# A change to a kernel

A Trainium2 kernel in Tile. Each change is traced through the code before it is run; then its result is given, and at the end why.

## The inputs

From the reference program:

~~~python
D_MODEL = 1024
BATCH = 1
SEQ = 256
DEPTH = 2
CTX_LEN = 256
GRID_W = 64
MLA_HEADS = 8
MLA_NOPE = 64
MLA_ROPE = 32
MLA_V = 64
MLA_QK = MLA_NOPE + MLA_ROPE
Q_LORA = 768
KV_LORA = 256
NA_HEADS = 8
NA_DIM = 64
NA_KH = 8
NA_KW = 16
D_FF = 4 * D_MODEL
N_BRANCH = 2
ROPE_BASE = 10000.0
ROPE_PAIRS = MLA_ROPE // 4
EPS = 1e-6
Q_BLOCK = 128
OFF_CQ = N_BRANCH * D_MODEL
OFF_CKV = OFF_CQ + Q_LORA
OFF_KR = OFF_CKV + KV_LORA
OFF_NA = OFF_KR + MLA_ROPE
IN_COLS = OFF_NA + 3 * NA_HEADS * NA_DIM
N_MEM = 256
GROUP_WIDTH = 512
D_MIX = 4 * GROUP_WIDTH
NORM_EPS = 1e-6
RET_HEADS = 4
RET_HEAD_DIM = 128
RET_CHUNK = 128
SSD_HEADS = 8
SSD_HEAD_DIM = 64
SSD_GROUPS = 2
SSD_STATE = 128
SSD_CONV = 4
SSD_CHUNK = 128
SSD_BC = SSD_GROUPS * SSD_STATE
SSD_CONV_DIM = GROUP_WIDTH + 2 * SSD_BC
SSD_NORM_GROUP = GROUP_WIDTH // SSD_GROUPS
DT_MIN = 1e-3
DT_MAX = 1e-1
A_INIT_MIN = 1.0
A_INIT_MAX = 16.0
SB_HEADS = 4
SB_HEAD_DIM = 128
SB_BLOCK = 128
MEM_HEADS = 4
MEM_HEAD_DIM = 128
def setup_inputs(seed=0):
    out = dict(first_inputs(seed))
    for name, value in second_inputs(seed + 1).items():
        if name != "x":
            out[name + "_2"] = value
    return out
def setup_inputs(seed=0):
    import zlib
    import numpy as np
    out = dict(_drawn_inputs(seed))
    spreads = {}
    factors = {'g_qa': 8.0,
     'g_mla_q': 8.0,
     'g_mla_k': 8.0,
     'g_na_q': 8.0,
     'g_na_k': 8.0,
     'rpb': 8.0,
     'pre_norm_g_2': 2.781,
     'post_norm_g_2': 4.782,
     'conv_b_2': 4.294,
     'd_skip_2': 200.0,
     'ssd_norm_g_2': 18.338,
     'mem_norm_g_2': 8.0}
    for name, (base, spread) in spreads.items():
        noise = np.random.default_rng([zlib.crc32(name.encode()), seed]).standard_normal(out[name].shape)
        drawn = base * np.exp(spread * noise) if base else spread * noise
        out[name] = jnp.asarray(drawn.astype(out[name].dtype))
    for name, factor in factors.items():
        out[name] = (out[name] * factor).astype(out[name].dtype)
    return out
~~~

## The kernel

This version passes the check below. Parts that the changes do not touch are left out, as marked.

~~~python
import numpy as np
import concourse.bass as bass
import concourse.tile as tile
from concourse import bacc as _bacc
from concourse import mybir
from concourse.bass_utils import run_bass_kernel_spmd
F32 = mybir.dt.float32
F32R = mybir.dt.float32r
I32 = mybir.dt.int32
AF = mybir.ActivationFunctionType
ALU = mybir.AluOpType
AX = mybir.AxisListType
PSUM = bass.MemoryType.PSUM
P = 128
EPS = 1e-6
WMAX = 1088
PC1 = 140
PC2 = 88
RSQRT_SEED = 0x5F3759DF
NEG = -1.0e30
LEAD = ((2600, 4000), (3000, 4000), (2600, 4000), (3000, 4000))
MLA_NS = (300, 420)
NA_NS = (310, 285)
class Body:
    def __init__(self, tc, a):
        self.tc, self.nc, self.a = tc, tc.nc, a
        self.n = 0
        self.fill = []
        self.bg = []
        self.credit = 0
        self.early = None
    def tl(self, pool, shape, dt, tag, bufs=None):
        self.n += 1
        kw = {} if bufs is None else {"bufs": bufs}
        return pool.tile(list(shape), dt, tag=tag, name=f"{tag}_{self.n}", **kw)
    def psum(self, tag, bufs):
        return self.tl(self.pp, [P, 512], F32, tag, bufs)
    def acc(self):
        return self.psum("acc", 3)
    def tp(self):
        return self.psum("tp", 3)
    def sc(self):
        return self.psum("s", 2)
    def mm(self, out, lhsT, rhs, start=True, stop=True):
        self.nc.tensor.matmul(out, lhsT, rhs, start=start, stop=stop)
    def mm3(self, out, a, b, start, stop):
        self.mm(out, a[0], b[1], start, False)
        self.mm(out, a[1], b[0], False, False)
        self.mm(out, a[0], b[0], False, stop)
    def tt(self, out, a, b, op):
        self.nc.vector.tensor_tensor(out, a, b, op)
    def stt(self, out, a, s, b, op0, op1):
        self.nc.vector.scalar_tensor_tensor(out, a, s, b, op0, op1)
    def ts(self, out, a, s1, s2, op0, op1=None):
        if op1 is None:
            self.nc.vector.tensor_scalar(out, a, s1, None, op0)
        else:
            self.nc.vector.tensor_scalar(out, a, s1, s2, op0, op1)
    def act(self, out, a, f, **kw):
        self.nc.scalar.activation(out, a, f, **kw)
    def copy(self, out, a):
        self.act(out, a, AF.Copy)
    def split(self, hi, lo, src):
        self.act(hi, src, AF.Copy)
        self.tt(lo, src, hi, ALU.subtract)
    def scaled(self, hi, lo, x, g):
        self.act(hi, x, AF.Identity, scale=g)
        self.stt(lo, x, g, hi, ALU.mult, ALU.subtract)
    def pair(self, pool, tag, t, bufs=None, parts=P):
        if t == 512:
            return (
                self.tl(pool, [P, 512], F32R, tag, bufs)[:parts],
                self.tl(pool, [P, 512], F32R, tag, bufs)[:parts],
            )
        x = self.tl(pool, [P, 512], F32R, tag, bufs)
        return x[:parts, 0:t], x[:parts, t : 2 * t]
    def load_w(self, src, n):
        raw = self.tl(self.wp, [P, WMAX], F32, "raw", 3)
        self.nc.sync.dma_start(raw[:, :n], src)
        hi = self.tl(self.wp, [P, WMAX], F32R, "whi", 3)
        lo = self.tl(self.wp, [P, WMAX], F32R, "wlo", 3)
        self.split(hi[:, :n], lo[:, :n], raw[:, :n])
        return hi, lo
    def hook(self, n=1):
        for _ in range(n):
            if self.fill:
                self.fill.pop(0)()
    def step(self, ns):
        self.credit += ns
        while self.credit > 0 and self.bg:
            d = next(self.bg[0], None)
            if d is None:
                self.bg.pop(0)
            else:
                self.credit -= d
    def flush(self):
        self.step(1.0e9)
        self.credit = 0
    def run(self, gen):
        for _ in gen:
            pass
    def later(self, f, *args):
        yield from f(*args)
    def weave(self, threads, depth, ns):
        threads, active = list(threads), []
        while threads or active:
            if threads and len(active) < depth:
                active.append(threads.pop(0))
            for th in list(active):
                if next(th, True):
                    active.remove(th)
                self.step(ns)
    def gemm_s(self, *args, **kw):
        self.run(self.gen_s(*args, **kw))
    def gemm_a(self, *args, **kw):
        self.run(self.gen_a(*args, **kw))
    def gen_s(self, src, kts, xs, t, evac, fill=0, m=1):
        w = self.load_w(src, len(kts) * P * m)
        w = [x[:, : len(kts) * P * m].rearrange("p (k c) -> p k c", k=len(kts)) for x in w]
        for o in range(m):
            acc = self.acc()[:, :t]
            for i, k in enumerate(kts):
                self.mm3(
                    acc,
                    (w[0][:, i, o * P : (o + 1) * P], w[1][:, i, o * P : (o + 1) * P]),
                    xs[k],
                    i == 0,
                    i == len(kts) - 1,
                )
                if i < len(kts) - 1:
                    yield 1.25 * t
            evac(o, acc)
            yield 1.25 * t
        self.hook(fill)
    def lockstep(self, evacs, kts, xs, t):
        ws, accs = [], []
        for w in self.ready:
            ws.append([x[:, : len(kts) * P].rearrange("p (k c) -> p k c", k=len(kts)) for x in w])
            accs.append(self.acc()[:, :t])
        for i, k in enumerate(kts):
            for w, acc in zip(ws, accs):
                self.mm3(acc, (w[0][:, i, :], w[1][:, i, :]), xs[k], i == 0, i == len(kts) - 1)
        for evac, acc in zip(evacs, accs):
            evac(0, acc)
    def gen_a(self, srcs, kpc, cols, xs, tiles, evac, fill=0, lock=False):
        ws = []
        for s in srcs:
            w = self.load_w(s, kpc * cols)
            ws.append([x[:, : kpc * cols].rearrange("p (k c) -> p k c", k=kpc) for x in w])
        last = len(srcs) * kpc - 1
        for i in range(0, len(tiles), 2):
            grp = tiles[i : i + 2]
            accs = [self.acc()[:, :cols] for _ in grp]
            for c, w in enumerate(ws):
                order = [(t, acc, k) for t, acc in zip(grp, accs) for k in range(kpc)]
                if lock:
                    order.sort(key=lambda x: x[2])
                for t, acc, k in order:
                    kk = c * kpc + k
                    xa = (xs[kk][0][:, t[0] : t[0] + P], xs[kk][1][:, t[0] : t[0] + P])
                    self.mm3(acc, xa, (w[0][:, k, :], w[1][:, k, :]), kk == 0, kk == last)
                    if kk == last:
                        evac(t[1], acc)
                    yield 1.25 * cols
        self.hook(fill)
    def rsqrt(self, src, shape, mul, add):
        nc, pool = self.nc, self.sp
        n = int(np.prod(shape[1:]))
        def t(dt=F32):
            x = self.tl(pool, [P, 32], dt, "rs", 10)[:, :n]
            return x.rearrange("p (a b) -> p a b", a=shape[1]) if len(shape) == 3 else x
        v, y, q, w = t(), t(), t(), t()
        self.ts(v, src, mul, add, ALU.mult, ALU.add)
# ... lines 174 to 179 left out
        self.tt(q, y, y, ALU.mult)
        self.stt(q, q, -0.5, v, ALU.mult, ALU.mult)
        self.stt(y, q, 1.5, y, ALU.add, ALU.mult)
        return y
    def tok_sum(self, s, t):
        ps = self.tp()
        for i in range(t // P):
            self.mm(ps[:, i : i + 1], s[:, i * P : (i + 1) * P], self.ones[:, 0:1])
        return ps[:, : t // P]
    def spread(self, y, nt):
        dg = self.tl(self.sp, [P, 512], F32, "tmp", 3)[:, : nt * P]
        self.tt(
            dg.rearrange("p (a b) -> p a b", a=nt),
            self.ident.unsqueeze(1).to_broadcast([P, nt, P]),
            y.unsqueeze(2).to_broadcast([P, nt, P]),
            ALU.mult,
        )
        ps = self.tp()[:, : nt * P]
        self.mm(ps, self.ones, dg)
        return ps
    def squares(self, xs, t):
        s = None
        for i, x in enumerate(xs):
            q = self.tl(self.sp, [P, 512], F32, "sq", 2)[:, :t]
            if i % 2 == 0 or i == len(xs) - 1:
                self.act(q, x, AF.Square)
            else:
                self.nc.gpsimd.tensor_tensor(q, x, x, ALU.mult)
            if s is None:
                s = q
            else:
                self.tt(s, s, q, ALU.add)
        return s
    def rms(self, xs, t, dim, lead=(0, 0), keep=None):
        s = self.squares(xs, t)
        self.step(lead[0])
        y = self.rsqrt(self.tok_sum(s, t), [P, t // P], 1.0 / dim, EPS)
        self.step(lead[1])
        r = self.spread(y, t // P)
        if keep:
            rb = self.tl(keep, [P, 512], F32, "rsb", 1)[:, :t]
            self.act(rb, r, AF.Copy)
            return rb
        self.flush()
        return r
    def raise_(self, dst, x, k, groups, new):
        hi, lo = new()
        for c0, c1, sa, _ in groups:
            self.scaled(hi[:, c0:c1], lo[:, c0:c1], x[:, c0:c1], sa[:, k : k + 1])
        dst.append((hi, lo))
    def ahead(self, srcs, xg, t, shift, out):
        ws = []
        for src in srcs:
            w = self.load_w(src, 1024)
            ws.append([x[:, :1024].rearrange("p (k c) -> p k c", k=8) for x in w])
        sh = self.tl(self.sp, [P, 8, 4], F32R, "shr", 1)
        pair = shift.rearrange("p r k -> p k r")
        self.split(sh[:, :, 0:2], sh[:, :, 2:4], pair)
        b = self.tl(self.sp, [P, 2, 2], F32, "bsh", 2)
        ps = self.tp()
        for i, w in enumerate(ws):
            for j in range(16):
                self.mm(ps[:, 4 * i : 4 * i + 4], w[j % 2][:, j // 2, :], sh[:, j // 2, :], j == 0, j == 15)
        ps = ps[:, 0:8].rearrange("p (a h b) -> p a h b", a=2, h=2)
        self.copy(b, ps[:, :, 0, :])
        self.tt(b, ps[:, :, 1, :], b, ALU.add)
        accs = [self.acc()[:, :t] for _ in srcs]
        for k in range(8):
            for w, acc in zip(ws, accs):
                self.mm3(acc, (w[0][:, k, :], w[1][:, k, :]), xg[k], k == 0, k == 7)
                yield 1.25 * t
        out.append((accs, b))
    def norm_mod(self, xs, t, groups, r, new=None):
        out = []
        for k, x in enumerate(xs):
            hi, lo = new() if new else self.pair(self.hp, "h", t, 16)
            u = self.tl(self.sp, [P, 512], F32, "tmp", 3)[:, :t]
            for c0, c1, sa, sb in groups:
                c = slice(c0, c1)
                self.stt(u[:, c], x[:, c], sa[:, k : k + 1], r[:, c], ALU.mult, ALU.mult)
                if sb is None:
                    self.split(hi[:, c], lo[:, c], u[:, c])
                else:
                    b = sb[:, k : k + 1]
                    self.act(hi[:, c], u[:, c], AF.Identity, bias=b)
                    self.stt(lo[:, c], u[:, c], b, hi[:, c], ALU.add, ALU.subtract)
            out.append((hi, lo))
        return out
    def softmax(self, s, nk, scale):
        nc = self.nc
        st = self.tl(self.sp, [P, 4], F32, "st", 8)
        nc.vector.tensor_reduce(st[:, 0:1], s[:, :nk], axis=AX.X, op=ALU.max, negate=True)
        b = st[:, 0:1]
        if not isinstance(scale, float) or scale != 1.0:
            self.ts(st[:, 3:4], b, scale, None, ALU.mult)
            b = st[:, 3:4]
        p = self.tl(self.sp, [P, 512], F32, "p", 3)[:, :nk]
        self.act(p, s[:, :nk], AF.Exp, bias=b, scale=scale, accum_out=st[:, 1:2])
        nc.vector.reciprocal(st[:, 2:3], st[:, 1:2])
        self.ts(p, p, st[:, 2:3], None, ALU.mult)
        return p
    def turn(self, p, nk, dst):
        tp = self.tp()[:, :nk]
        for j in range(nk // P):
            self.nc.tensor.transpose(tp[:, j * P : (j + 1) * P], p[:, j * P : (j + 1) * P], self.ident)
        self.copy(dst, tp.rearrange("p (a b) -> p a b", a=nk // P))
    def ada_chunk(self, l, m, kt):
        if self.early is not None:
            raw = self.tl(self.early, [P, 1024], F32, "early", 8)
        else:
            raw = self.tl(self.wp, [P, WMAX], F32, "raw", 3)
        self.nc.sync.dma_start(raw[:, :1024], self.a["w_ada"][l, m, kt])
        if kt == 0:
            self.ada_acc = self.acc()
        acc = self.ada_acc
        for g in range(4):
            self.mm(
# ... lines 297 to 302 left out
        if kt == 7:
            e = self.tl(self.sp, [P, 512], F32, "tmp", 3)[:, :256]
            self.nc.vector.tensor_copy(e, acc[:, :256])
            tp = self.tp()[:, :256]
            for b in range(2):
                self.nc.tensor.transpose(tp[:, b * P : (b + 1) * P], e[:, b * P : (b + 1) * P], self.ident)
            bias = self.col1(l, 16 + 8 * m, 8).rearrange("p (g b) -> p b g", b=2)
            for r in range(2):
                self.tt(
                    self.mods[l][:, m, r, :].rearrange("p (g b) -> p b g", b=2),
                    tp.rearrange("p (b g q) -> p b g q", b=2, g=4)[:, :, :, r],
                    bias,
                    ALU.add,
                )
    def col1(self, l, o, n):
        return self.pcol[:, l * PC1 + o : l * PC1 + o + n]
    def col2(self, l, o, n):
        b = 2 * PC1 + l * PC2 + o
        return self.pcol[:, b : b + n]
    def build(self):
        tc, nc, a = self.tc, self.nc, self.a
        with (
            tc.tile_pool(name="cp", bufs=1) as cp,
            tc.tile_pool(name="wp", bufs=3) as wp,
            tc.tile_pool(name="hp", bufs=16) as hp,
            tc.tile_pool(name="sp", bufs=2) as sp,
            tc.tile_pool(name="pp", bufs=2, space=PSUM) as pp,
            tc.tile_pool(name="dp", bufs=1, space=bass.MemoryType.DRAM) as dp,
        ):
            self.cp, self.wp, self.hp, self.sp, self.pp, self.dp = cp, wp, hp, sp, pp, dp
            kc = self.tl(cp, [P, a["kc1"].shape[1]], F32, "kc")
            nc.sync.dma_start(kc, a["kc1"])
# ... lines 335 to 340 left out
            self.sil = self.tl(cp, [P, 8, 32], F32, "sil")
            nc.vector.memset(self.sil, 0.0)
            th = self.tl(cp, [P, 8, 2], F32, "cth")
            self.act(th, cc, AF.Tanh, scale=0.5)
            self.stt(th, th, 1.0, cc, ALU.add, ALU.mult)
            self.ts(self.sil[:, :, 0:2], th, 0.5, None, ALU.mult)
            self.mods = [self.tl(cp, [P, 6, 2, 8], F32, f"mod{l}") for l in range(2)]
            self.memd = self.tl(dp, [P, 3072], F32, "memd")
            order = [(0, m, k) for m in (1, 0, 2, 4, 3, 5) for k in range(8)]
            order += [(1, m, k) for m in (1, 0, 2, 4, 3, 5) for k in range(8)]
            self.fill = [lambda o=o: self.ada_chunk(*o) for o in order]
            self.mem_y = None
            with tc.tile_pool(name="s0", bufs=1) as s0:
# ... lines 354 to 358 left out
                rr = self.tl(s0, [P, 512], F32, "r0")
                nc.vector.tensor_copy(rr, self.rms(xs, 512, 1024))
                self.hook(16)
                self.early = None
                self.norm1(0, xs, rr)
            self.attention(0)
            with tc.tile_pool(name="xp", bufs=1) as xp:
# ... lines 366 to 371 left out
                with tc.tile_pool(name="mk", bufs=1) as mk:
# ... lines 373 to 375 left out
                    self.hybrid(1, mkv)
    def memory_h(self, l, new, pairs):
        xs = new()
        for k in range(8):
# ... lines 380 to 393 left out
    def memory_k(self, l, h, kv):
        for o in range(4):
            yield from self.gen_s(
                self.a["w_memk"][l, o], range(8), h, 256,
                lambda _, acc, o=o: self.tt(kv[:, o * 256 : o * 256 + 256], acc, self.mem_r, ALU.mult),
            )
    def memory_v(self, l, h, kv):
        for g in range(2):
            def ev(t, acc, g=g):
                c = t * 512 + g * 256
                self.act(kv[:, c : c + 256], acc, AF.Identity, scale=self.mem_y[:, t : t + 1])
            yield from self.gen_a(
                [self.a["w_memv"][l, g, i] for i in range(2)], 4, 256, h, [(0, 0), (P, 1)], ev,
            )
    def norm1(self, l, xs, r):
        self.ready = [self.load_w(self.a["w_s1"][l, 6 + o], 1024) for o in range(2)]
        self.h = self.norm_mod(xs, 512, self.groups1(l), r)
    def groups1(self, l):
        mods = self.mods[l]
        ga = self.tl(self.sp, [P, 2, 8], F32, "ga", 2)
        for i in range(2):
            self.stt(ga[:, i, :], mods[:, 1, i, :], 1.0, self.col1(l, 0, 8), ALU.add, ALU.mult)
        return [(0, 256, ga[:, 1, :], mods[:, 0, 1, :]), (256, 512, ga[:, 0, :], mods[:, 0, 0, :])]
    def attention(self, l):
        tc, nc, a = self.tc, self.nc, self.a
        last = l == 1
        tq = 256 if last else 512
        q0 = 512 - tq
        qts = [2, 3] if last else [0, 1, 2, 3]
        with tc.tile_pool(name=f"at{l}", bufs=2) as ap:
            self.ap = ap
            self.na_bufs = 14 if last else 20
            kr = self.tl(ap, [P, 4, 32], F32, "kr", 1)
            na = {}
            def na_group(g):
                which = ("k", "q", "v")[g // 2]
                c0 = (g % 2) * 256
                tls = [(t * P, t) for t in (qts if which == "q" else range(4))]
                if g % 2 == 0:
                    for _, t in tls:
                        na[which, t] = self.tl(ap, [P, 512], F32, "A", self.na_bufs)
                def ev(t, acc):
                    self.copy(na[which, t][:, c0 : c0 + 256], acc[:, :256])
                    if g < 2:
                        self.copy(kr[:, t, 16 * g : 16 * g + 16], acc[:, 256:272])
                if g < 2:
                    srcs, cols = [a["w_kr"][l, g, i] for i in range(2)], 272
                else:
                    srcs, cols = [a["w_na"][l, g - 2, i] for i in range(2)], 256
                return self.gen_a(srcs, 4, cols, h, tls, ev)
            with tc.tile_pool(name=f"p1{l}", bufs=1) as p1:
                h = self.h
                hq = [(u[:, q0:], v[:, q0:]) for u, v in h]
                def lowrank(base, n, hx, t, gcol, lock=False):
                    raws, state = [], {}
                    def ev(_, acc):
                        r = self.tl(p1, [P, 512], F32, "p1", 8)[:, :t]
                        self.act(r, acc, AF.Copy)
                        q = self.tl(self.sp, [P, 512], F32, "sq", 2)[:, :t]
                        self.act(q, acc, AF.Square)
                        if "s" in state:
                            self.tt(state["s"], state["s"], q, ALU.add)
                        else:
                            state["s"] = q
                        raws.append(r)
                    m = 2 if lock else 0
                    if m:
                        self.lockstep([ev] * 2, range(8), hx, t)
                    for o in range(m, n):
                        self.gemm_s(a["w_s1"][l, base + o], range(8), hx, t, ev)
                    def finish():
                        y = self.rsqrt(self.tok_sum(state["s"], t), [P, t // P], 1.0 / (n * P), EPS)
                        rb = self.spread(y, t // P)
                        out = []
                        for k in range(n):
                            hi, lo = self.pair(ap, "A", t, self.na_bufs)
                            u = self.tl(self.sp, [P, 512], F32, "tmp", 3)[:, :t]
                            self.stt(u, raws[k], self.col1(l, gcol + k, 1), rb, ALU.mult, ALU.mult)
                            self.split(hi, lo, u)
                            out.append((hi, lo))
                        return out
# ... lines 475 to 481 left out
            y = [None] * 4
            with tc.tile_pool(name=f"ml{l}", bufs=1) as mp:
                q = self.tl(mp, [P, len(qts), 768], F32, "q")
                k = self.tl(mp, [P, 4, 768], F32, "k")
                v = self.tl(mp, [P, 4, 512], F32, "v")
                rq = self.mla_proj(l, q, k, v, kr, cq, ckv, qts, q0)
                g = self.tl(self.sp, [P, 1], F32, "gqk", 2)
                self.stt(g, self.col1(l, 72, 1), 96**-0.5, self.col1(l, 73, 1), ALU.mult, ALU.mult)
                self.bg = [self.later(na_group, i) for i in (2, 3, 4, 5)]
                threads = []
                for hp in range(4):
                    def prep(hp=hp):
                        out = []
                        for j in range(2):
                            c = slice((2 * hp + j) * 96, (2 * hp + j) * 96 + 96)
                            out.append(
                                self.qk_t(
                                    96, {t: q[:, t - qts[0], c] for t in qts},
                                    [k[:, t, c] for t in range(4)], g, qts,
                                )
                            )
                        return out, None
                    threads += self.attend(
                        y, hp, prep, [0, 0], 96, qts,
                        lambda t, j, hp=hp: v[:, t, (2 * hp + j) * 64 : (2 * hp + j) * 64 + 64],
                        lambda i, j, hp=hp: rq[:, i * 8 + 2 * hp + j : i * 8 + 2 * hp + j + 1],
                    )
                self.weave(threads, 4, MLA_NS[l])
                self.flush()
            with tc.tile_pool(name=f"th{l}", bufs=1) as thp:
                def gate(o, dst):
                    t = self.tl(thp, [P, tq], F32, "th", 16)
                    dst.append(t)
                    def ev(_, acc):
                        self.act(t, acc, AF.Tanh, scale=0.5)
                    return self.gen_s(a["w_s1"][l, o], range(8), hq, tq, ev, fill=1)
                th1, th2 = [], []
                for o in range(8):
                    self.run(gate(8 + o, th1))
                def ev1(o, acc, c=0):
                    t = th1[c * 2 + o]
                    self.stt(t, t, 1.0, acc, ALU.add, ALU.mult)
                for c in range(4):
                    self.gemm_s(
                        a["w_mla_o"][l, c], range(4), y, tq,
                        lambda o, acc, c=c: ev1(o, acc, c), m=2,
                    )
                self.na_prep(l, na, qts)
                g = self.tl(self.sp, [P, 1], F32, "gqk", 2)
                self.tt(g, self.col1(l, 74, 1), self.col1(l, 75, 1), ALU.mult)
                yn = [None] * 4
                self.bg = [self.later(gate, 16 + o, th2) for o in range(8)]
                threads = []
                for hp in range(4):
                    def prep(hp=hp):
                        c = slice(hp * P, hp * P + P)
                        qk = self.qk_t(
                            P, [na["q", t][:, c] if t in qts else None for t in range(4)],
                            [na["k", t][:, c] for t in range(4)], g, qts,
                        )
                        bias = []
                        for j in range(2):
                            b = self.tl(ap, [P, 2, 256], F32, "bias", 2)
                            nc.sync.dma_start(b, a["rpb"][l, 2 * hp + j])
                            bias.append(b)
                        return [qk, qk], bias
                    threads += self.attend(
                        yn, hp, prep, [0, 64], 64, qts,
                        lambda t, j, hp=hp: na["v", t][:, hp * P + j * 64 : hp * P + j * 64 + 64],
                    )
                self.weave(threads, 4, NA_NS[l])
                self.flush()
                m = []
                def ev2(o, acc, c=0):
                    i = c * 2 + o
                    self.stt(th2[i], th2[i], 1.0, acc, ALU.add, ALU.mult)
                    self.tt(th2[i], th2[i], th1[i], ALU.add)
                    hi, lo = self.pair(self.hp, "h", tq, 16)
                    self.split(hi, lo, th2[i])
                    m.append((hi, lo))
                for c in range(4):
                    self.gemm_s(
                        a["w_na_o"][l, c], range(4), yn, tq,
                        lambda o, acc, c=c: ev2(o, acc, c), m=2,
                    )
                self.m = m
    def mla_proj(self, l, q, k, v, kr, cq, ckv, qts, q0):
        nc, a = self.nc, self.a
        sp = self.sp
        for g in range(3):
            self.gemm_a(
                [a["w_uq"][l, g, i] for i in range(2)], 3, 256, cq,
                [(t * P - q0, t) for t in qts],
                lambda t, acc, g=g: self.copy(q[:, t - qts[0], g * 256 : g * 256 + 256], acc),
            )
        def ev(t, acc, c):
            if c == 0:
                self.copy(
                    k[:, t, :].rearrange("p (h d) -> p h d", h=8)[:, :, 0:64],
                    acc.rearrange("p (h d) -> p h d", h=8),
                )
            else:
                self.copy(v[:, t, :], acc)
        for c in range(2):
            self.gemm_a(
                [a["w_ukv"][l, c]], 2, 512, ckv, [(t * P, t) for t in range(4)],
                lambda t, acc, c=c: ev(t, acc, c),
            )
        kh4 = k.rearrange("p t (h d) -> p t h d", h=8)
        qh4 = q.rearrange("p t (h d) -> p t h d", h=8)
        nq = len(qts)
        st = self.tl(self.ap, [P, 2, 32], F32, "st2", 2)
        for i, t in enumerate(qts):
            s1 = self.tl(self.ap, [P, 768], F32, "big", 2)
            self.act(s1, q[:, i, :], AF.Square)
            nc.vector.tensor_reduce(
                st[:, 0, i * 8 : i * 8 + 8], s1.rearrange("p (h d) -> p h d", h=8), axis=AX.X, op=ALU.add
            )
        rq = self.tl(self.ap, [P, 32], F32, "rq", 1)
        nc.vector.tensor_copy(
            rq[:, : nq * 8], self.rsqrt(st[:, 0, : nq * 8], [P, nq * 8], 1.0 / 96, EPS)
        )
        tabs = []
        for o in (76, 108):
            g = self.col1(l, o, 32).rearrange("p (c d) -> p c d", c=2)
            tb = self.tl(self.ap, [P, 2, 2, 2, 16], F32, "ropeg", 2)
            for i in range(2):
                for c in range(2):
                    self.tt(
# ... lines 611 to 621 left out
        self.tt(sk, kr, kr, ALU.mult)
        nc.vector.tensor_reduce(s4, sk, axis=AX.X, op=ALU.add)
        self.rotate(kr[:, 2:4, :].unsqueeze(2), tabs[1], 1)
        self.tt(kr[:, 0:2, :], kr[:, 0:2, :], self.col1(l, 108, 32).unsqueeze(1).to_broadcast([P, 2, 32]), ALU.mult)
        for t in range(4):
            s2 = self.tl(self.ap, [P, 768], F32, "big", 2)[:, 0:512].rearrange("p (h d) -> p h d", h=8)
            self.act(s2, kh4[:, t, :, 0:64], AF.Square)
            nc.vector.tensor_reduce(st[:, 1, t * 8 : t * 8 + 8], s2, axis=AX.X, op=ALU.add)
        kk = st[:, 1, :].rearrange("p (t h) -> p t h", t=4)
        self.tt(kk, kk, s4.unsqueeze(2).to_broadcast([P, 4, 8]), ALU.add)
# ... lines 632 to 642 left out
    def rotate(self, x, tab, n):
        w = []
        for i in range(2):
            u = self.tl(self.sp, [P, 512], F32, "tmp", 3)[:, : n * 64].rearrange(
                "p (t h d) -> p t h d", t=2, h=n
            )
            self.tt(u, x, tab[:, i].unsqueeze(2).to_broadcast([P, 2, n, 32]), ALU.mult)
            w.append(u)
        self.tt(x[:, :, :, 0:16], w[0][:, :, :, 0:16], w[0][:, :, :, 16:32], ALU.subtract)
        self.tt(x[:, :, :, 16:32], w[1][:, :, :, 0:16], w[1][:, :, :, 16:32], ALU.add)
    def na_prep(self, l, na, qts):
        nc, sp = self.nc, self.sp
        for w, tiles in (("q", qts), ("k", range(4))):
            st = self.tl(self.ap, [P, 2, 32], F32, "st2", 2)[:, 0, :]
            n = len(tiles)
            for i, t in enumerate(tiles):
                s = self.tl(self.ap, [P, 768], F32, "big", 2)[:, 0:512]
                self.act(s, na[w, t], AF.Square)
                nc.vector.tensor_reduce(
                    st[:, i * 8 : i * 8 + 8], s.rearrange("p (h d) -> p h d", h=8), axis=AX.X, op=ALU.add
                )
            m, e = (1.0, 64 * EPS) if w == "q" else (1.0 / 64, EPS)
            r = self.rsqrt(st[:, : n * 8], [P, n * 8], m, e)
            for i, t in enumerate(tiles):
                x = na[w, t].rearrange("p (h d) -> p h d", h=8)
                self.tt(x, x, r[:, i * 8 : i * 8 + 8].unsqueeze(2).to_broadcast([P, 8, 64]), ALU.mult)
    def qk_t(self, d, qs, ks, g, qts):
        nc = self.nc
        out = []
        for which, src, tiles in (("q", qs, qts), ("k", ks, range(4))):
            tp = self.tp()
            c0 = tiles[0] * P
            for t in tiles:
                nc.tensor.transpose(tp[:d, t * P : t * P + P], src[t], self.ident)
            hi = self.tl(self.ap, [P, 512], F32R, "qk", 8)
            lo = self.tl(self.ap, [P, 512], F32R, "qk", 8)
            if which == "q":
                self.act(hi[:d, c0:], tp[:d, c0:], AF.Identity, scale=g[:d])
                self.stt(lo[:d, c0:], tp[:d, c0:], g[:d], hi[:d, c0:], ALU.mult, ALU.subtract)
            else:
                self.split(hi[:d], lo[:d], tp[:d])
            out.append((hi, lo))
        return out
    def attend(self, dst, hp, prep, r0, d, qts, vsel, scale=None):
        t = 256 if len(qts) == 2 else 512
        st = {}
        def start():
            st["qk"], st["bias"] = prep()
            dst[hp] = self.pair(self.ap, "A", t, self.na_bufs)
            yield
            yield
        def item(lat, j, i, tok):
            nk = 512 if lat else 256
            if i == 0:
                st[lat, j] = self.tl(self.ap, [P, 4, 256], F32, "pt", 3)
            (qhi, qlo), (khi, klo) = st["qk"][j]
            rows = slice(r0[j], r0[j] + d)
            s = self.sc()
            c = slice(tok * P, tok * P + P)
            self.mm3(s[:, :nk], (qhi[rows, c], qlo[rows, c]), (khi[rows, :nk], klo[rows, :nk]), True, True)
            if lat and st["bias"] is not None:
                self.tt(s[:, 256:512], s[:, 256:512], st["bias"][j][:, i, :], ALU.add)
            p = self.softmax(s, nk, 1.0 if scale is None else scale(qts.index(tok), j))
            yield
            yield
            self.turn(p, nk, st[lat, j][:, 0 : nk // P, i * P : i * P + P])
        def reduce(lat):
            yield
            yield
            n = 4 if lat else 2
            yp = self.tp()[:, 0:256]
            for kt in range(n):
                for j in range(2):
                    self.mm(
                        yp[64 * j : 64 * j + 64], vsel(kt, j), st[lat, j][:, kt, :], kt == 0, kt == n - 1
                    )
            c = slice(t - 256, t) if lat else slice(0, 256)
            hi, lo = dst[hp]
            self.split(hi[:, c], lo[:, c], yp)
        out = [start()]
        for lat in (True, False):
            tiles = [i for i in qts if (i >= 2) == lat]
            if tiles:
                out += [item(lat, j, i, tok) for j in range(2) for i, tok in enumerate(tiles)]
                out.append(reduce(lat))
        return out
    def ffn(self, l, t):
        tc, nc, a = self.tc, self.nc, self.a
        x, m, mods = self.x, self.m, self.mods[l]
        t0 = 512 - t
        groups = [(256 - t0, 512 - t0, 0)] + ([(0, 256, 1)] if t == 512 else [])
        xs = [x[:, k, t0:] for k in range(8)]
        gt = self.tl(self.sp, [P, 2, 8], F32, "ga", 2)
        self.ts(gt, mods[:, 2, :, :], 0.5, None, ALU.mult)
        with tc.tile_pool(name=f"ff{l}", bufs=1) as fp:
            def mem_tiles():
                z = self.tl(fp, [P, 8, 256], F32, "memT")
                return [z[:, k, :] for k in range(8)]
            mh = self.memory_h(l, mem_tiles, lambda: self.pair(fp, "memh", 256, 8))
            kv = self.tl(fp, [P, 1024], F32, "kv")
            ga = self.tl(self.sp, [P, 2, 8], F32, "ga", 2)
            for r in range(2):
                self.stt(ga[:, r, :], mods[:, 4, r, :], 1.0, self.col1(l, 8, 8), ALU.add, ALU.mult)
            gm = [(c0, c1, ga[:, r, :], mods[:, 3, r, :]) for c0, c1, r in groups]
            xg = []
            for o in range(8):
                def ev(_, acc, o=o):
                    for c0, c1, r in groups:
                        c = slice(c0, c1)
                        self.stt(xs[o][:, c], acc[:, c], gt[:, r, o : o + 1], xs[o][:, c], ALU.mult, ALU.add)
                    self.raise_(xg, xs[o], o, gm, lambda: self.pair(fp, "hid", t, 32))
                self.gemm_s(a["w_out"][l, o], range(8), m, t, ev, fill=1)
            first = []
            self.bg = [self.ahead([a["w_ff1"][l, o] for o in range(2)], xg, t, mods[:, 3, :, :], first)]
            self.bg += [self.memory_k(l, mh, kv)]
            rb = self.rms(xs, t, 1024, LEAD[2 * l], fp)
            self.flush()
            hid = []
            def square(u):
                nc.gpsimd.tensor_tensor(u, u, u, ALU.mult)
                hi, lo = self.pair(fp, "hid", t, 32)
                self.split(hi, lo, u)
                hid.append((hi, lo))
            accs, b = first[0]
            for i, acc in enumerate(accs):
                u = self.tl(self.sp, [P, 512], F32, "tmp", 3)[:, :t]
                self.tt(u, acc, rb, ALU.mult)
                for c0, c1, r in groups:
                    self.act(u[:, c0:c1], u[:, c0:c1], AF.Relu, bias=b[:, i, r : r + 1])
                square(u)
            self.ready = [self.load_w(a["w_ff1"][l, o], 1024) for o in (2, 3)]
            h = self.norm_mod(xs, t, gm, rb)
            nc.sync.dma_start(self.memd[:, 2048 * l : 2048 * l + 1024], kv)
            nh = 2 if t == 512 else 1
            per = 32 // nh
            for hf in range(nh):
                if hf:
                    hid = []
                def ev(_, acc):
                    u = self.tl(self.sp, [P, 512], F32, "tmp", 3)[:, :t]
                    self.act(u, acc, AF.Relu)
                    square(u)
                if hf == 0:
                    self.lockstep([ev] * 2, range(8), h, t)
                for o in range(0 if hf else 4, per):
                    self.gemm_s(a["w_ff1"][l, hf * per + o], range(8), h, t, ev, fill=1)
                for o in range(8):
                    acc = self.acc()[:, :t]
                    for kg in range(per // 8):
                        w = self.load_w(a["w_ff2"][l, o, hf * (per // 8) + kg], 1024)
                        w = [z[:, :1024].rearrange("p (k c) -> p k c", k=8) for z in w]
                        for k in range(8):
                            kk = kg * 8 + k
                            self.mm3(acc, (w[0][:, k, :], w[1][:, k, :]), hid[kk], kk == 0, kk == per - 1)
                        self.hook(1)
                    for c0, c1, r in groups:
                        c = slice(c0, c1)
                        self.stt(
                            xs[o][:, c], acc[:, c], mods[:, 5, r, o : o + 1], xs[o][:, c], ALU.mult, ALU.add
                        )
            if l == 0:
                kv = self.tl(fp, [P, 1024], F32, "kv")
                self.bg = [self.memory_v(0, mh, kv)]
                rb = self.rms(xs, t, 1024, LEAD[1])
                nc.sync.dma_start(self.memd[:, 1024:2048], kv)
                self.norm1(1, xs, rb)
    def hybrid(self, l, mkvs):
        tc, nc, a = self.tc, self.nc, self.a
        sp = self.sp
        xs = [self.x[:, k, 256:512] for k in range(8)]
        with tc.tile_pool(name=f"hy{l}", bufs=1) as yp:
            self.yp = yp
            kc = self.tl(yp, [P, a["kc2"].shape[1]], F32, "kc2")
            nc.sync.dma_start(kc, a["kc2"])
# ... lines 817 to 821 left out
            pg = self.col2(l, 0, 8)
            hx = self.hx if l else [self.pre(0, k) for k in range(8)]
            ry = self.rsqrt(self.tok_sum(self.squares(xs, 256), 256), [P, 2], 1.0 / 1024, EPS)
            tk = self.tl(yp, [P, 2], F32, "tk")
            nc.vector.tensor_copy(tk, ry)
            h = self.norm_mod(xs, 256, [(0, 256, pg, None)], self.spread(ry, 2))
            ys = [None] * 16
            def new():
                return self.f1()
            def proj(o, ev):
                return self.gen_s(a["w_s2"][l, o], range(8), h, 256, lambda _, acc: ev(acc))
            def plain(o, dst):
                t = new()
                dst.append(t)
                return proj(o, lambda acc: self.act(t, acc, AF.Copy))
            def gate(o, dst):
                t = new()
                dst.append(t)
                def ev(acc):
                    u = self.tl(self.yp, [P, 256], F32, "hg", 2)
                    self.act(u, acc, AF.Tanh, scale=0.5)
                    self.stt(t, u, 1.0, acc, ALU.add, ALU.mult)
                return proj(o, ev)
            def out(i, src):
                hi, lo = self.pair(self.hp, "h", 256, 16)
                self.split(hi, lo, src)
                ys[i] = (hi, lo)
            rv = self.tl(yp, [P, 2, 512], F32, "rv")
# ... lines 850 to 852 left out
            def ev0(t, acc):
                y = tk[:, t : t + 1]
                self.act(rv[:, t, 0:256], acc[:, 0:256], AF.Identity, scale=y)
                self.act(dt[:, t, :], acc[:, 256:264], AF.Identity, scale=y)
            self.gemm_a([a["w_dt"][l, i] for i in range(2)], 4, 264, hx, toks, ev0, lock=True)
            def vgroup(i, dst, c0):
                return self.gen_a(
                    [a["w_v2"][l, i, j] for j in range(2)], 4, 256, hx, toks,
                    lambda t, acc: self.act(
                        dst[:, t, c0 : c0 + 256], acc, AF.Identity, scale=tk[:, t : t + 1]
                    ),
                )
# ... lines 865 to 867 left out
            def conv(o):
                s = xc[o] = new()
                def ev(acc):
                    b = self.tl(yp, [P, 260], F32, "pad", 2)
                    nc.gpsimd.memset(b[:, 0:3], 0.0)
                    self.act(b[:, 3:259], acc, AF.Copy)
                    c = self.tl(self.yp, [P, 256], F32, "hg", 2)
                    self.act(c, acc, AF.Identity, bias=cb[:, o : o + 1], scale=cw[:, 24 + o : 25 + o])
                    for kk in range(3):
                        self.stt(
# ... lines 878 to 893 left out
            delta, da = self.ssd_delta(l, dt)
            def spin(o, dst):
                t = new()
                dst.append(t)
                def ev(acc):
                    sw = self.tl(self.yp, [P, 256], F32, "hg", 2)
                    self.act(sw[0:64], acc[64:128], AF.Copy)
                    self.act(sw[64:128], acc[0:64], AF.Copy)
                    self.tt(t, acc, self.rcos, ALU.mult)
                    nc.gpsimd.tensor_tensor(sw, sw, self.rsin, ALU.mult)
                    nc.gpsimd.tensor_tensor(t, t, sw, ALU.add)
                return proj(o, ev)
            def bank(f, o, n, dst):
                return [self.later(f, o + i, dst) for i in range(n)]
            self.bg = bank(spin, 12, 4, rq) + bank(spin, 16, 4, rk) + bank(gate, 20, 4, rg)
# ... lines 909 to 917 left out
            def half(o):
                t = new()
                tot.append(t)
                return self.gen_s(
                    a["w_out2"][l, 0, o], range(8), ys, 256, lambda _, acc: self.act(t, acc, AF.Copy)
                )
# ... lines 924 to 951 left out
                def ev(_, acc, o=o):
                    self.tt(tot[o], acc, tot[o], ALU.add)
# ... lines 954 to 966 left out
    def pre(self, l, k):
        hi, lo = self.pair(self.hp, "h", 256, 16)
        self.scaled(hi, lo, self.x[:, k, 256:512], self.col2(l, k, 1))
        return hi, lo
    def f1(self):
        return self.tl(self.yp, [P, 256], F32, "f", 29)
    def ssd_delta(self, l, dt):
        sp = self.sp
        pr = self.col2(l, 72, 16)
        def t():
            return self.tl(self.yp, [P, 2, 8], F32, "dl", 12)
# ... lines 978 to 999 left out
    def ssd(self, l, xc, half, da, zg, out):
        nc, yp, sp = self.nc, self.yp, self.sp
# ... lines 1002 to 1021 left out
        us = []
        def pair(p):
            ws = []
            for j in range(2):
                hd = 2 * p + j
                st = self.tl(yp, [P, 3, 128], F32, "seg", 2)
                self.ts(st[:, 0, :], self.strict, da[:, 0, hd : hd + 1], None, ALU.mult)
                self.ts(st[:, 1, :], self.strict, da[:, 1, hd : hd + 1], None, ALU.mult)
                self.ts(st[:, 2, :], self.ones, da[:, 1, hd : hd + 1], None, ALU.mult)
                s = self.sc()
                self.mm(s[:, 0:256], st[:, 0, :], self.tri1, True, False)
                self.mm(s[:, 128:256], st[:, 2, :], self.tri1[:, 0:128], False, True)
                self.mm(s[:, 256:384], st[:, 1, :], self.tri1[:, 0:128])
                w = self.tl(yp, [P, 384], F32, "w384", 6)
                self.act(w, s[:, 0:384], AF.Exp)
                nc.gpsimd.tensor_tensor(w, w, cbs[hd // 4], ALU.mult)
                ws.append(w)
            yield
            y = self.tp()[:, 0:256]
            for j in range(2):
                hd = 2 * p + j
                c = slice(hd * 64, hd * 64 + 64)
                self.mm(y[64 * j : 64 * j + 64], xdt[0][:, c], ws[j][:, 0:256], True, False)
                self.mm(y[64 * j : 64 * j + 64, 128:256], xdt[1][:, c], ws[j][:, 256:384], False, True)
            u = self.f1()
            d = self.col2(l, 68, 4)
            dh = self.tl(sp, [P, 1], F32, "dh", 2)
            self.ts(dh, d[:, p : p + 1], 0.5, None, ALU.mult)
            self.stt(u, xc[p], dh, y, ALU.mult, ALU.add)
            self.tt(u, u, zg[p], ALU.mult)
            us.append(u)
# ... lines 1053 to 1069 left out
    def retention(self, rq, rk, rv, rg, out):
# ... lines 1071 to 1101 left out
        for p in range(2):
            rb = self.spread(r[:, 4 * p : 4 * p + 4], 4)
            for j in range(2):
# ... lines 1105 to 1107 left out
                out(hd, us[hd])
    def stick(self, bq, bk, sv, bg, out):
        nc, yp, sp = self.nc, self.yp, self.sp
        sc = P**-0.5
# ... lines 1112 to 1121 left out
        self.act(e, e, AF.Ln, bias=1.0)
        mask = self.bmask.unsqueeze(1).to_broadcast([P, 2, 128])
        def diag(x, hd):
            return x[:, hd, :].rearrange("p (b c) -> p b c", b=3)[:, 0:3:2, :]
# ... lines 1126 to 1147 left out
def _s(w, kts=8, cols=P):
    l, k, c = w.shape
    w = w.reshape(l, k // (kts * P), kts, P, c // cols, cols)
    return np.ascontiguousarray(w.transpose(0, 4, 1, 3, 2, 5)).reshape(
        l, c // cols, k // (kts * P), P, kts * cols
    )
def _colmaj(v):
    return v.reshape(-1, P).T
def _t(x):
    return np.ascontiguousarray(x.T.reshape(8, P, -1).transpose(1, 0, 2))
def _layout(i):
    f = lambda n: np.asarray(i[n])
    L = 2
# ... lines 1161 to 1196 left out
        b.reshape(L, 8, 2, P, 256).transpose(0, 1, 3, 2, 4).astype(np.float32, copy=False)
# ... lines 1198 to 1262 left out
def kernel(**inputs):
    d = _layout(inputs)
    nc = _bacc.Bacc("TRN2", target_bir_lowering=False, num_devices=1)
    aps = {k: nc.dram_tensor(k, v.shape, F32, kind="ExternalInput").ap() for k, v in d.items()}
    aps["out"] = nc.dram_tensor("out", (P, 8, 256), F32, kind="ExternalOutput").ap()
    with tile.TileContext(nc) as tc:
        Body(tc, aps).build()
    r = run_bass_kernel_spmd(nc, [d], core_ids=[0])
    y = np.asarray(r.results[0]["out"])
    return np.ascontiguousarray(y.transpose(1, 0, 2).reshape(1024, 256).T)[None]
~~~

## The check

Each version is built for the chip and then run in the instruction-level simulator with its race detector on. The run must end, and the outputs must be finite and agree with the reference within bounds. A version can fail by a data race, a semaphore race, a deadlock, NaN or inf, wrong values, a read of memory that it has not written, or a refusal by the build. The simulator fills memory that was never written with NaN and refuses most reads of bytes that still belong to an earlier tile. Tile gives a tile its slot at its first write; tiles of one tag take their slots in the order in which the code first writes them, while other ready work may be reordered; a deadlock over slots is found when the kernel is built.

## Change 1, to the kernel above

~~~diff
--- before.py
+++ after.py
@@ -222,33 +222,42 @@
             return rb
         self.flush()
         return r
-    def raise_(self, dst, x, k, groups, new):
-        hi, lo = new()
+    def lift(self, dst, x, k, groups, shift, new):
+        part = []
         for c0, c1, sa, _ in groups:
-            self.scaled(hi[:, c0:c1], lo[:, c0:c1], x[:, c0:c1], sa[:, k : k + 1])
-        dst.append((hi, lo))
-    def ahead(self, srcs, xg, t, shift, out):
+            hi, lo = new(), new()
+            n = c1 - c0
+            self.scaled(hi[:, 0:n], lo[:, 0:n], x[:, c0:c1], sa[:, k : k + 1])
+            if not part:
+                self.split(hi[:, n : n + 2], lo[:, n : n + 2], shift[:, :, k])
+            part.append((hi, lo))
+        dst.append(part)
+    def ahead(self, srcs, xg, groups, out):
         ws = []
         for src in srcs:
             w = self.load_w(src, 1024)
             ws.append([x[:, :1024].rearrange("p (k c) -> p k c", k=8) for x in w])
-        sh = self.tl(self.sp, [P, 8, 4], F32R, "shr", 1)
-        pair = shift.rearrange("p r k -> p k r")
-        self.split(sh[:, :, 0:2], sh[:, :, 2:4], pair)
-        b = self.tl(self.sp, [P, 2, 2], F32, "bsh", 2)
-        ps = self.tp()
-        for i, w in enumerate(ws):
-            for j in range(16):
-                self.mm(ps[:, 4 * i : 4 * i + 4], w[j % 2][:, j // 2, :], sh[:, j // 2, :], j == 0, j == 15)
-        ps = ps[:, 0:8].rearrange("p (a h b) -> p a h b", a=2, h=2)
-        self.copy(b, ps[:, :, 0, :])
-        self.tt(b, ps[:, :, 1, :], b, ALU.add)
-        accs = [self.acc()[:, :t] for _ in srcs]
+        accs = [[self.sc() if i else self.acc() for i in range(len(groups))] for _ in srcs]
         for k in range(8):
             for w, acc in zip(ws, accs):
-                self.mm3(acc, (w[0][:, k, :], w[1][:, k, :]), xg[k], k == 0, k == 7)
-                yield 1.25 * t
-        out.append((accs, b))
+                for i, (hi, lo) in enumerate(xg[k]):
+                    n = 256 if i else 258
+                    self.mm3(
+                        acc[i][:, 0:n], (w[0][:, k, :], w[1][:, k, :]), (hi[:, 0:n], lo[:, 0:n]), k == 0, k == 7
+                    )
+                    yield 320
+        for acc in accs:
+            b = self.tl(self.sp, [P, 2], F32, "bsh", 4)
+            self.nc.vector.tensor_copy(b, acc[0][:, 256:258])
+            out.append((acc, b))
+    def settle(self, first, groups, rb, new, f):
+        for acc, b in first:
+            u = new()
+            for i, (c0, c1, _, _) in enumerate(groups):
+                r = 1 if c0 == 0 and len(groups) == 2 else 0
+                self.tt(u[:, c0:c1], acc[i][:, 0:256], rb[:, c0:c1], ALU.mult)
+                self.act(u[:, c0:c1], u[:, c0:c1], f, bias=b[:, r : r + 1])
+            yield u
     def norm_mod(self, xs, t, groups, r, new=None):
         out = []
         for k, x in enumerate(xs):
@@ -750,10 +759,12 @@
                     for c0, c1, r in groups:
                         c = slice(c0, c1)
                         self.stt(xs[o][:, c], acc[:, c], gt[:, r, o : o + 1], xs[o][:, c], ALU.mult, ALU.add)
-                    self.raise_(xg, xs[o], o, gm, lambda: self.pair(fp, "hid", t, 32))
+                    self.lift(
+                        xg, xs[o], o, gm, mods[:, 3, :, :], lambda: self.tl(fp, [P, 512], F32R, "hid", 32)
+                    )
                 self.gemm_s(a["w_out"][l, o], range(8), m, t, ev, fill=1)
             first = []
-            self.bg = [self.ahead([a["w_ff1"][l, o] for o in range(2)], xg, t, mods[:, 3, :, :], first)]
+            self.bg = [self.ahead([a["w_ff1"][l, o] for o in range(2)], xg, gm, first)]
             self.bg += [self.memory_k(l, mh, kv)]
             rb = self.rms(xs, t, 1024, LEAD[2 * l], fp)
             self.flush()
@@ -763,12 +774,9 @@
                 hi, lo = self.pair(fp, "hid", t, 32)
                 self.split(hi, lo, u)
                 hid.append((hi, lo))
-            accs, b = first[0]
-            for i, acc in enumerate(accs):
-                u = self.tl(self.sp, [P, 512], F32, "tmp", 3)[:, :t]
-                self.tt(u, acc, rb, ALU.mult)
-                for c0, c1, r in groups:
-                    self.act(u[:, c0:c1], u[:, c0:c1], AF.Relu, bias=b[:, i, r : r + 1])
+            for u in self.settle(
+                first, gm, rb, lambda: self.tl(self.sp, [P, 512], F32, "tmp", 3)[:, :t], AF.Relu
+            ):
                 square(u)
             self.ready = [self.load_w(a["w_ff1"][l, o], 1024) for o in (2, 3)]
             h = self.norm_mod(xs, t, gm, rb)
~~~

### Trace

**Step 1, the diff by hunk.**
- `raise_` becomes `lift`: each column group now gets its own `hi` and `lo` [P,512] tile. The first group also stores `shift[:, :, k]` in columns n to n+2.
- `ahead`: tile "shr" and the separate "tp" product go. One PSUM bank per (source, group) is taken, "acc" for i=0 and "s" for i=1. Widths are 258 and 256. "bsh" becomes [P,2] with 4 bufs.
- `settle` is new: it multiplies by `rb`, then applies the activation with bias `b[:, r]`.
- `ffn`, w_out loop: `lift` is called with `mods[:, 3, :, :]` and raw "hid" tiles.
- `ffn`, `self.bg`: `ahead` is passed `gm`.
- `ffn`, consumption: a loop over `settle(...)` feeds `square`.

**Step 2, "hid" slots.** Is 32 enough? With t=512, `groups` has two entries, so each k takes 4 tiles and eight k take 32, exactly the bufs. With t=256 each k takes 2, so 16. The next "hid" first writes come from `square`, after `self.flush()` has emitted every matmul of `ahead` that reads these tiles. Their releases depend only on readers already emitted, and `settle` reads PSUM and `b`, not "hid". No cycle is formed. The tile shape [P,512] F32R is that of `pair`, so space does not grow under this tag.

**Step 3, PSUM banks.** The pool has 3 acc + 3 tp + 2 s = 8 banks, which is all of them. For t=512, `accs` takes 2 "acc" and 2 "s". During `ahead` and `memory_k`, `rms` uses "tp" only, and `memory_k` goes through `gen_s`, which takes "acc" one at a time. The third acc slot serves it, and each evacuation into `kv` frees it. Both "s" slots were last used by `item` in attention, whose readers precede. An `ada_acc` left open would take the third acc; step 5 counts 40 chunks by then, a multiple of 8, so none is open.

**Step 4, widths and accumulation.** `acc[0][:, 0:258]` is 1032 bytes of a 2048-byte bank. Each bank holds one accumulation group, so a start at k=0 clears no other group's bits, consistent with the Trainium skill's PSUM page, where a first matmul clears the bits of its whole bank in the quadrants that it writes. At k=0, 3 and 7 the three matmuls of `mm3` use the same 258 columns: start is only on the first of k=0 and stop only on the last of k=7. Columns 258 to 511 of "hid" stay unwritten and are not read. For i=1 only 0:256 is read. These operands are legal: SBUF into TensorE, and ScalarE or VectorE reading PSUM.

**Step 5, who writes the shift before its new first read?** The new read is `self.split(hi[:, n : n + 2], lo[:, n : n + 2], shift[:, :, k])` with `shift` = `mods[:, 3, :, :]`. It is emitted inside `ev`, the evacuation of each w_out product. The writer is `ada_chunk(l, 3, 7)`, whose `kt == 7` branch writes `self.mods[l][:, m, r, :]`. Chunks run only as `hook` pops them from `self.fill`, in the order m = 1, 0, 2, 4, 3, 5, eight chunks each.

The count for l=0, over printed lines:
- `build`: `self.hook(16)` runs chunks 1–16, so m=1 and m=0 are done, just what `groups1` needs.
- `attention(0)`: the eight `gate(8 + o, th1)` runs have `fill=1`, so chunks 17–24 finish m=2.
- The eight `gate(16 + o, th2)` runs through `self.bg` are chunks 25–32, finishing m=4. The other printed gemms there leave `fill` at 0.
- `ffn(0)`: `gt` reads m=2 and `ga` reads m=4, both just finished.
- w_out loop with `fill=1`: chunks 33–40 are m=3, kt=0 to 7.

In `gen_s` the order is `evac(o, acc)`, a yield, and only then `self.hook(fill)`. Run by hand:
- o=0: `ev` calls `lift` with k=0 when 32 chunks have run, none of m=3. Chunk 33 (kt=0) follows.
- o=3: `lift` with k=3 has only kt=0 to 2 behind it. These only accumulate in `ada_acc`.
- o=7: `lift` with k=7 has kt=0 to 6 behind it. Chunk 40 then runs and finally writes `mods[0][:, 3]`.

So all eight shift reads are emitted before the only write of those bytes.

**Step 6, could anything else order or supply it?** Tile traces dependences in the order of emission. A read emitted before the write becomes a WAR pair, so the later write waits for the read, not the reverse. The split cannot be delayed until chunk 40. There is no data race, since the pair is ordered.

Does another line initialise `mods`? The printed creation, `self.tl(cp, [P, 6, 2, 8], F32, f"mod{l}")`, has no memset, while `self.sil` beside it has one.

The old code passed because `gm` carries `mods[:, 3, r, :]` only as an access pattern. `raise_` ignored it with `_`, `ahead` read it after the eight hooks, and `norm_mod` came later still. The exact fit of 40 chunks to the old read supports the count.

Parts of `build`, `attention` and `memory_h` are left out; a hook hidden there could shift the count. The printed reads sit exactly at 16 and 32, so nothing printed asks for one.

**Step 7, consequence.** For l=0 the ScalarE copy to `hi[:, 256:258]` reads 16 floats per partition, over the eight k, of a tile that has its slot from the m=1 write but has never been written at m=3. The simulator holds NaN there. These bytes feed `lo`, acc[0][:, 256:258], `b`, the bias and both first hidden tiles.

**Step 8, l=1.** Layer 0's ffn adds 12 + 16 ff1 hooks and 32 ff2 hooks to the 40, or 100 against 96 chunks. All of `mods[1]` is written by then, so the order is right there.

**Step 9, `settle`.** For t=512 the groups are (256,512) with r=0 and (0,256) with r=1. The test `c0 == 0 and len(groups) == 2` gives 0, then 1. For t=256, c0=0 with one group gives r=0. Columns 256 and 257 of acc[0] hold rows r=0 and r=1 of the shift product, so the indices agree. Four "bsh" slots cover the two live tiles. "tmp" is taken once per yield, with `square` reading it before the next is taken. This part is sound.

**Step 10, weighing.** Slots, banks, widths and indices close. The moved read of `mods[:, 3]` does not: on the printed schedule it precedes its writer in every trip of layer 0, whatever the timing. The forecast is a read of never-written SBUF, met first in `lift` at o=0. The remaining doubt is a hook in the omitted lines.

Verdict before the run: it reads memory that it has not written, or goes out of bounds (chance of passing: 9 in 100).

### Result

The version read memory that it had not written, or went out of bounds.

~~~text
RuntimeError: Attempt to read data for sbuf tensor mod0_6_84 (id: 11) accessed memory that's uninitialized
~~~

## Trying a fix

Steps 5 to 7 already found this fault. The message's `mod0_6_84` is the layer 0 `mods` tile, tag `mod0`, and the uninitialized bytes are the `m=3` shift read in `lift`. A repair can move that read behind chunk 40.

~~~diff
--- before.py
+++ after.py
@@ -223,5 +223,5 @@
         self.flush()
         return r
-    def lift(self, dst, x, k, groups, shift, new):
+    def lift(self, dst, x, k, groups, new):
         part = []
         for c0, c1, sa, _ in groups:
@@ -229,9 +229,7 @@
             n = c1 - c0
             self.scaled(hi[:, 0:n], lo[:, 0:n], x[:, c0:c1], sa[:, k : k + 1])
-            if not part:
-                self.split(hi[:, n : n + 2], lo[:, n : n + 2], shift[:, :, k])
             part.append((hi, lo))
         dst.append(part)
-    def ahead(self, srcs, xg, groups, out):
+    def ahead(self, srcs, xg, groups, shift, out):
         ws = []
         for src in srcs:
@@ -240,4 +238,6 @@
         accs = [[self.sc() if i else self.acc() for i in range(len(groups))] for _ in srcs]
         for k in range(8):
+            hi, lo = xg[k][0]
+            self.split(hi[:, 256:258], lo[:, 256:258], shift[:, :, k])
             for w, acc in zip(ws, accs):
                 for i, (hi, lo) in enumerate(xg[k]):
@@ -761,9 +761,9 @@
                         self.stt(xs[o][:, c], acc[:, c], gt[:, r, o : o + 1], xs[o][:, c], ALU.mult, ALU.add)
                     self.lift(
-                        xg, xs[o], o, gm, mods[:, 3, :, :], lambda: self.tl(fp, [P, 512], F32R, "hid", 32)
+                        xg, xs[o], o, gm, lambda: self.tl(fp, [P, 512], F32R, "hid", 32)
                     )
                 self.gemm_s(a["w_out"][l, o], range(8), m, t, ev, fill=1)
             first = []
-            self.bg = [self.ahead([a["w_ff1"][l, o] for o in range(2)], xg, gm, first)]
+            self.bg = [self.ahead([a["w_ff1"][l, o] for o in range(2)], xg, gm, mods[:, 3, :, :], first)]
             self.bg += [self.memory_k(l, mh, kv)]
             rb = self.rms(xs, t, 1024, LEAD[2 * l], fp)
~~~

`ahead` starts only after the `w_out` loop, so its shift reads follow chunk 40. Each split precedes the matmuls of its own k, and the first group is 256 wide in both layers, so columns 256:258 are the right ones. No tile or bank is added. The remaining risks are a fault in the 258-column accumulation or the four-bank layout that the first error hid, and a left-out hook; the printed counts speak against both. Chance of passing: 88 in 100.

The patched version passed the check.

The run confirms that the moved `self.split` meets written bytes, and the check finds no further fault; the patched version was not run on a chip. The patch cures the fault: all eight shift reads now follow the write of m=3. It gives up only the place of that split, which no longer runs inside the `w_out` loop. The widened matmuls, the separate tiles per group and `settle` all stay.

## Why change 1 failed

The rule comes from the code: a row of `mods` exists only once its `kt == 7` chunk has been popped, and a callback of `gen_s` runs before the pop of its own gemm. The old `ahead` was protected by its place behind the loop. A chip would be harmed too (not run): whatever bytes lay in that row would enter the bias of the first two hidden tiles of layer 0.

The trace in hindsight. The forecast was right. Step 5 decided it, by counting 32 chunks before `ffn` and placing the evacuation ahead of the hook. The recount of steps 5 and 8 agrees. The doubt in steps 6 and 10 was that hooks in left-out lines might finish m=3 before the reads. The failing run rules that out, since it met an unwritten part of the layer 0 tile, and the patched version, with the same hooks and a later read, shows that m=3 is written by the time `ahead` reads it. The slot, bank, width and index findings of steps 2, 3, 4 and 9 agree with that pass, in the simulator only.

To carry over. When a change moves a read of a value into an earlier callback, and its writer is background work popped from a list, count the pops up to the new read and check whether the callback runs before or after its own pop.
